# A change to a kernel

A Trainium2 kernel in raw Bass. Each change is traced through the code before it is run; then its result is given, and at the end why.

## The inputs

From the reference program:

~~~python
D_MODEL = 1024
BATCH = 1
SEQ = 256
DEPTH = 2
CHUNK = 64
N_MIXERS = 2
POOL_WINDOWS = (2, 4, 8, 16)
N_POOL_GROUPS = len(POOL_WINDOWS)
POOL_GROUP_DIM = D_MODEL // N_POOL_GROUPS
HEAD_DIM = 64
N_HEADS = D_MODEL // HEAD_DIM
Q_BLOCK = 128
D_FF_DENSE = ((8 * D_MODEL // 3 + 127) // 128) * 128
N_EXPERTS = 8
TOP_K = 2
D_FF_EXPERT = 7 * D_MODEL // 2
RMS_EPS = 1e-6
N_POOL_LAYERS = (DEPTH + 1) // 2
N_ATTN_LAYERS = DEPTH // 2
N_DENSE_LAYERS = (DEPTH + 1) // 2
N_MOE_LAYERS = DEPTH // 2
NEG_INF = -1e30
kernel_name = "hybrid_pool_fox_moe_trunk"
_drawn_inputs = setup_inputs
def setup_inputs(seed: int = 0) -> dict:
    key = jax.random.key(seed)
    ks = jax.random.split(key, 16)
    D, H = D_MODEL, N_HEADS
    def nrm(k, shape, fan_in):
        return jax.random.normal(k, shape, jnp.float32) * (fan_in ** -0.5)
    x = jax.random.normal(ks[0], (BATCH, SEQ, D), jnp.float32)
    norm_g = 1.0 + 0.05 * jax.random.normal(ks[1], (DEPTH, 4, D), jnp.float32)
    pool_w = nrm(ks[2], (N_POOL_LAYERS, N_POOL_GROUPS, POOL_GROUP_DIM, POOL_GROUP_DIM), POOL_GROUP_DIM)
    pool_scale = 1.0 + 0.1 * jax.random.normal(ks[3], (N_POOL_LAYERS, D), jnp.float32)
    attn_w_in = nrm(ks[4], (N_ATTN_LAYERS, D, 3 * D + H), D)
    attn_b_f = 3.0 + 0.5 * jax.random.normal(ks[5], (N_ATTN_LAYERS, H), jnp.float32)
    attn_w_out = nrm(ks[6], (N_ATTN_LAYERS, D, D), D)
    ffn_w_gate = nrm(ks[7], (N_DENSE_LAYERS, D, D_FF_DENSE), D)
    ffn_w_up = nrm(ks[8], (N_DENSE_LAYERS, D, D_FF_DENSE), D)
    ffn_w_down = nrm(ks[9], (N_DENSE_LAYERS, D_FF_DENSE, D), D_FF_DENSE)
    moe_w_router = nrm(ks[10], (N_MOE_LAYERS, D, N_EXPERTS), D)
    moe_w_gate = nrm(ks[11], (N_MOE_LAYERS, N_EXPERTS, D, D_FF_EXPERT), D)
    moe_w_up = nrm(ks[12], (N_MOE_LAYERS, N_EXPERTS, D, D_FF_EXPERT), D)
    moe_w_down = nrm(ks[13], (N_MOE_LAYERS, N_EXPERTS, D_FF_EXPERT, D), D_FF_EXPERT)
    return {"x": x, "norm_g": norm_g, "pool_w": pool_w, "pool_scale": pool_scale,
            "attn_w_in": attn_w_in, "attn_b_f": attn_b_f, "attn_w_out": attn_w_out,
            "ffn_w_gate": ffn_w_gate, "ffn_w_up": ffn_w_up, "ffn_w_down": ffn_w_down,
            "moe_w_router": moe_w_router, "moe_w_gate": moe_w_gate,
            "moe_w_up": moe_w_up, "moe_w_down": moe_w_down}
def setup_inputs(seed=0):
    import zlib
    import numpy as np
    out = dict(_drawn_inputs(seed))
    spreads = {}
    factors = {}
    for name, (base, spread) in spreads.items():
        noise = np.random.default_rng([zlib.crc32(name.encode()), seed]).standard_normal(out[name].shape)
        drawn = base * np.exp(spread * noise) if base else spread * noise
        out[name] = __import__('jax').numpy.asarray(drawn.astype(out[name].dtype))
    for name, factor in factors.items():
        out[name] = (out[name] * factor).astype(out[name].dtype)
    return out
~~~

## The kernel

This version passes the check below. Parts that the changes do not touch are left out, as marked.

~~~python
from contextlib import ExitStack
import numpy as np
import concourse.bass as bass
from concourse import mybir
P = 128
D = 1024
KB = D // P
T = 256
TB = T // P
HALF = 512
POOL_WINDOWS = (2, 4, 8, 16)
POOL_G = len(POOL_WINDOWS)
H = 16
HD = D // H
F_DENSE = 2816
FG = 256
N_FG = F_DENSE // FG
E = 8
# ... lines 19 to 25 left out
FFN_U0 = 1
V_U0 = FFN_U0 + 3 * N_FG
QK_U0 = V_U0 + 4
OUT_U0 = QK_U0 + H // 2
MOE_U0 = OUT_U0 + 4
ROUND_UNITS = 6 * N_EG
SELECT_STEPS = 11
X_ROUNDS = 3
C_IDENT = 0
C_TRI = 128
# ... lines 36 to 39 left out
C_ALL = 1024
# ... lines 41 to 44 left out
    for tb in range(TB):
        for i, to in enumerate((sel, sel2)):
# ... lines 47 to 49 left out
    for tb in range(TB):
# ... lines 51 to 57 left out
    for tb in range(TB):
# ... lines 59 to 66 left out
def trunk(nc, x_d, norm_g, pool_w, pool_scale, w_in, b_f, w_out, ffn_gate, ffn_up, ffn_down,
# ... lines 68 to 75 left out
    with ExitStack() as ctx:
        def sb(name, shape, dt=f32):
            return ctx.enter_context(nc.sbuf_tensor(name, shape, dt))
        def sem(name):
            return ctx.enter_context(nc.semaphore(name))
# ... lines 81 to 84 left out
        xn = sb("xn", [P, TB, D])
        h_hi = sb("h_hi", [P, KB, T], f32r)
        h_lo = sb("h_lo", [P, KB, T], f32r)
        with nc.sbuf_tensor("o_hi", [P, KB, T], f32r) as o_hi:
            pass
        y = sb("y", [P, TB, D])
        gain = sb("gain", [P, 2, D])
        consts = sb("consts", [P, C_ALL])
        sums = sb("sums", [P, 8, TB, 2])
        root_t = sb("root_t", [P, 5, TB])
        rstd = sb("rstd", [P, 8, TB])
        silu = sb("silu", [P, HALF])
        act = sb("act", [P, HALF])
        aT_hi = sb("aT_hi", [P, HALF], f32r)
        aT_lo = sb("aT_lo", [P, HALF], f32r)
# ... lines 100 to 107 stand in the diff
                return attn.enter_context(nc.sbuf_tensor(name, shape, dt))
            head_row = sa("head_row", [H, H, P])
            v = sa("v", [P, TB, D])
            qk = sa("qk", [P, 2 * T])
# ... lines 112 to 121 stand in the diff
            den = sa("den", [P, H // 2, 4])
            rden = sa("rden", [P, H // 2, 4])
        ye = sb("ye", [P, D])
        sel = sb("sel", [P, TB, P])
# ... lines 126 to 131 stand in the diff
        topf = sb("topf", [P, TB, 2])
        gate = sb("gate", [P, TB, 2])
        gtmp = sb("gtmp", [P, TB, 3])
# ... lines 135 to 145 left out
        bank = [ctx.enter_context(nc.psum_tensor(f"bank{i}", [P, HALF], f32)) for i in range(8)]
        ident = consts[:, C_IDENT:C_IDENT + P]
# ... lines 148 to 150 left out
        unit_used = sem("unit_used")
# ... lines 152 to 154 left out
        heads_in = sem("heads_in")
        small_in = sem("small_in")
        gain_first = [sem("gain_first0"), sem("gain_first1")]
        gain_in = [sem("gain_in0"), sem("gain_in1")]
        out_in = sem("out_in")
        sq_done = sem("sq_done")
        dve = sem("dve")
        xn_done = sem("xn_done")
        tr_done = sem("tr_done")
        h_hi_done = sem("h_hi_done")
# ... lines 165 to 170 stand in the diff
        aT_psum = sem("aT_psum")
        aT_hi_done = sem("aT_hi_done")
        aT_lo_done = sem("aT_lo_done")
        small_hi = sem("small_hi")
        small_lo = sem("small_lo")
        f_psum = sem("f_psum")
# ... lines 177 to 184 stand in the diff
        k_done = sem("k_done")
        s_psum = sem("s_psum")
        mx_done = sem("mx_done")
        exp_done = sem("exp_done")
        p_done = sem("p_done")
        pT_psum = sem("pT_psum")
        pT_done = sem("pT_done")
# ... lines 192 to 197 stand in the diff
        m_done = sem("m_done")
        rank_psum = sem("rank_psum")
        rtab_done = sem("rtab_done")
# ... lines 201 to 209 left out
        acc_done = sem("acc_done")
# ... lines 211 to 220 left out
        def u_gate(g):
            return FFN_U0 + (0 if g == 0 else 3 * g - 1 + 0)
        def u_up(g):
            return u_gate(g) + 1
        def u_down(g):
            return FFN_U0 + (3 * g + 4 if g < N_FG - 1 else 3 * g + 2)
        def j_gate(g):
            return 0 if g == 0 else 6 * g - 2
        def j_up(g):
# ... lines 230 to 235 stand in the diff
            if phase == 0:
                return t[:, 2 * b:2 * b + 2, :]
            return t[:, 4 * (b % 2):4 * (b % 2) + 4, (b // 2) * P:(b // 2 + 1) * P]
# ... lines 239 to 242 left out
        def _(sp):
            def rows(w, first, blocks, col, n):
                return w[first * P:(first + blocks) * P, col:col + n].rearrange("(b p) n -> p b n", p=P)
            def load(u, src, n):
                if u >= RAW_SLOTS:
                    sp.wait_ge(lo_ready, u - RAW_SLOTS + 1)
                sp.dma_start(part(raw, u % RAW_SLOTS, n), src).then_inc(raw_in[u % RAW_SLOTS], 16)
            for tb in range(TB):
                sp.dma_start(x[:, tb, :], x_d[0, tb * P:(tb + 1) * P, :]).then_inc(x_in[tb], 16)
# ... lines 252 to 260 stand in the diff
                    elif u == u_up(g):
                        load(u, rows(ffn_up[0], 0, KB, g * FG, FG), FG)
                    elif u == u_down(g):
# ... lines 264 to 295 left out
            rounds = sp.value_load(rtab_i[0:1, 0:1], min_val=E, max_val=E + X_ROUNDS)
# ... lines 297 to 305 left out
        def _(sc):
            def split_hi(slot, raw_slot, arrived, used):
                sc.wait_ge(raw_in[raw_slot], arrived)
                if used is not None:
                    sc.wait_ge(unit_used, used)
                nc.scalar.activation(w_hi[:, slot, :], raw[:, raw_slot, :], ACT.Copy).then_inc(hi_ready, 1)
            def hi(u):
# ... lines 313 to 328 stand in the diff
            for tb in range(TB):
                sc.wait_ge(x_in[tb], 16)
                squares(0, tb)
            hi(0)
# ... lines 333 to 343 stand in the diff
            def silu_group(q, used):
                sc.wait_ge(unit_used, used)
                if q is not None:
                    sc.wait_ge(act_done, q)
                nc.scalar.activation(silu[:, :], bank[0][:, :], ACT.Silu).then_inc(silu_done, 1)
            def aT_high(q):
                sc.wait_ge(aT_psum, q)
# ... lines 351 to 354 left out
            for g in range(N_FG):
                if g < N_FG - 1:
# ... lines 357 to 359 left out
                    if g > 0:
                        sc.wait_ge(unit_used, u_down(g - 1) + 1)
                    aT_high(g + 1)
                    hi(u_down(g) + 1)
                else:
                    hi(V_U0)
# ... lines 366 to 383 stand in the diff
                sc.wait_ge(unit_used, V_U0 + 2 * half + 2)
                for tb in range(TB):
                    nc.scalar.activation(v[:, tb, half * HALF:(half + 1) * HALF], bank[4 + 2 * half + tb][:, :],
                                         ACT.Copy).then_inc(v_done, 1)
# ... lines 388 to 398 left out
            for j in range(H // 2):
# ... lines 400 to 407 left out
                for i in range(2):
                    for b in range(TB):
                        sc.wait_ge(mx_done, 2 * j + i + 1)
                        nc.scalar.activation(logit[:, i, b * P:(2 * b + 1) * P], logit[:, i, b * P:(2 * b + 1) * P],
                                             ACT.Exp, bias=nmx[:, j, 2 * i + b:2 * i + b + 1],
                                             accum_out=den[:, j, 2 * i + b:2 * i + b + 1]).then_inc(exp_done, 1)
            pT_copy(H // 2 - 1)
# ... lines 415 to 427 stand in the diff
                sc.wait_ge(he_psum, r1)
                for i in range(2):
                    nc.scalar.activation(h_hi[:, 4 * i:4 * i + 4, 0:P], bank_blocks(3, 6 + i),
                                         ACT.Copy).then_inc(he_hi_done, 1)
            he_hi(1)
            sc.wait_ge(rtab_done, 1)
            rounds = sc.value_load(rtab_i[0:1, 0:1], min_val=E, max_val=E + X_ROUNDS)
            with sc.Fori(0, rounds) as r:
# ... lines 436 to 444 left out
                for g in range(N_EG):
# ... lines 446 to 457 left out
                    else:
                        hi_e(j_down(g))
                        hi_e(j_down(g) + 1)
                        sc.wait_ge(unit_used, used(j_down(g - 1) + 1))
# ... lines 462 to 464 left out
                he_hi(r + 2)
                sc.wait_ge(unit_used, used(ROUND_UNITS - 1))
                nc.scalar.activation(ye[:, 0:HALF], bank[4][:, :], ACT.Copy).then_inc(ye_act, 1)
# ... lines 468 to 478 stand in the diff
            def link(ins):
                steps[0] += 1
                ins.then_inc(dve, 1)
                ve.wait_ge(dve, steps[0])
            def split_lo(slot, raw_slot, ready):
                ve.wait_ge(hi_ready, ready)
                nc.vector.tensor_tensor(w_lo[:, slot, :], raw[:, raw_slot, :], w_hi[:, slot, :].bitcast(f32),
# ... lines 486 to 554 stand in the diff
                                        ALU.subtract).then_inc(small_lo, 1)
            def gated(q, used):
                ve.wait_ge(silu_done, q)
                ve.wait_ge(unit_used, used)
                ve.wait_ge(aT_psum, q - 1) if not isinstance(q, int) or q > 1 else None
                nc.vector.tensor_tensor(act[:, :], silu[:, :], bank[1][:, :], ALU.mult).then_inc(act_done, 1)
            def aT_low(q):
                ve.wait_ge(aT_hi_done, q)
# ... lines 563 to 566 left out
            for g in range(N_FG):
                if g < N_FG - 1:
# ... lines 569 to 572 left out
                    gated(g + 2, u_up(g + 1) + 1)
                else:
# ... lines 575 to 594 stand in the diff
            def out_lo(j):
                ve.wait_ge(o_hi_done, j + 1)
                nc.vector.tensor_tensor(o_lo[:, j, :], bank[6][:, 0:T], o_hi[:, j, :].bitcast(f32),
                                        ALU.subtract).then_inc(o_lo_done, 1)
            for j in range(H // 2):
                lo(QK_U0 + j + 2)
                ve.wait_ge(q_done, j + 1)
# ... lines 602 to 606 left out
                for i in range(2):
# ... lines 608 to 616 left out
                    nc.vector.tensor_scalar(nmx[:, j, 2 * i:2 * i + 2], mx[:, j, 2 * i:2 * i + 2], -1.0, None,
                                            ALU.mult).then_inc(mx_done, 1)
                for i in range(2):
                    ve.wait_ge(exp_done, 4 * j + 2 * i + 2)
                    link(nc.vector.reciprocal(rden[:, j, 2 * i:2 * i + 2], den[:, j, 2 * i:2 * i + 2]))
                    for b in range(TB):
                        lt = logit[:, i, b * P:(2 * b + 1) * P]
                        step = nc.vector.tensor_scalar(lt, lt, rden[:, j, 2 * i + b:2 * i + b + 1], None, ALU.mult)
                    step.then_inc(p_done, 1)
# ... lines 626 to 645 stand in the diff
            for tb in range(TB):
                step = nc.vector.max_index(topi[:, tb, :], top[:, tb, :], lg[:, tb, :])
            link(step)
            link(nc.vector.tensor_copy(topf[:, :, :], topi[:, :, 0:2]))
            nc.vector.tensor_tensor(gtmp[:, :, 0:1], top[:, :, 1:2], top[:, :, 0:1], ALU.subtract).then_inc(gap_done, 1)
# ... lines 651 to 696 left out
            with ve.Fori(0, rounds) as r:
# ... lines 698 to 724 left out
                nc.vector.tensor_copy(ye[:, HALF:D], bank[5][:, :]).then_inc(ye_dve, 1)
                with ve.If(r < rounds - 1):
                    lo_e(ROUND_UNITS + 1)
                ve.wait_ge(sc_psum, r + 1)
                ve.wait_ge(acc_done, r * 4 + 2)
                for tb in range(TB):
                    for half in range(2):
                        cols = slice(half * HALF, (half + 1) * HALF)
# ... lines 733 to 739 stand in the diff
            def three(out, a_hi, a_lo, b_hi, b_lo, first, last):
                mm(out, a_hi, b_hi, start=first, stop=False)
                mm(out, a_hi, b_lo, start=False, stop=False)
                return mm(out, a_lo, b_hi, start=False, stop=last)
            def weights(u, n):
# ... lines 745 to 759 stand in the diff
            for k in range(KB):
                at = bank[k // 2]
# ... lines 762 to 768 left out
            hi, lo = weights(0, FG)
            for tb in range(TB):
                tok = slice(tb * P, (tb + 1) * P)
                for g in range(POOL_G):
                    to = bank[4 + 2 * tb + g // 2][:, (g % 2) * FG:(g % 2 + 1) * FG]
                    for i in range(2):
                        k = 2 * g + i
# ... lines 776 to 800 stand in the diff
                    pe.wait_ge(silu_done, g + 1)
                    ffn_in(u_gate(g + 1), bank[0])
# ... lines 803 to 806 left out
                hi, lo = weights(u_down(g), D)
                for tb in range(TB):
                    for half in range(2):
                        cols = slice(half * HALF, (half + 1) * HALF)
                        for f in range(2):
                            tok = slice(f * T + tb * P, f * T + (tb + 1) * P)
                            step = three(bank[4 + 2 * tb + half][:, :], aT_hi[:, tok], aT_lo[:, tok],
                                         hi[:, f, cols], lo[:, f, cols], g == 0 and f == 0, g == N_FG - 1 and f == 1)
# ... lines 815 to 844 stand in the diff
                for i in range(2):
                    pe.wait_ge(p_done, 2 * j + i + 1)
# ... lines 847 to 850 left out
                    nc.tensor.transpose(bank[4 + i][:, 2 * P:3 * P], logit[:, i, 2 * P:3 * P], ident).then_inc(pT_psum, 1)
                if j > 0:
                    pe.wait_ge(o_lo_done, j)
                for i in range(2):
                    pe.wait_ge(pT_done, 2 * j + i + 1)
                    c = (2 * j + i) * HD
                    to = bank[6][i * HD:(i + 1) * HD, :]
# ... lines 858 to 860 left out
            for j in range(H // 2):
                hi, lo = weights(QK_U0 + j, T)
# ... lines 863 to 866 left out
                for i in range(2):
                    for k in range(KB):
                        cols = slice(i * P, (i + 1) * P)
# ... lines 870 to 876 left out
                for i in range(2):
# ... lines 878 to 880 left out
                    for b in range(TB):
                        to = bank[1 + i][:, b * P:b * P + (b + 1) * P]
                        mm(to, qk[h0:h0 + HD, b * P:(b + 1) * P], qk[h0:h0 + HD, T:T + (b + 1) * P],
                           start=True, stop=False)
                        step = mm(to, head_row[:, 2 * j + i, :], ncT[:, 0:(b + 1) * P], start=False, stop=True)
                    step.then_inc(s_psum, 1)
# ... lines 887 to 914 stand in the diff
            mm(bank[5][:, 0:E], before, mboth[:, 0, :], start=True, stop=True)
            mm(bank[5][:, E:2 * E], ones, mboth[:, 0, :], start=True, stop=False)
            mm(bank[5][:, E:2 * E], before, mboth[:, 1, :], start=False, stop=True)
            mm(bank[5][:, 2 * E:3 * E], ones, mboth[:, 0, :], start=True, stop=False)
            mm(bank[5][:, 2 * E:3 * E], ones, mboth[:, 1, :], start=False, stop=True).then_inc(rank_psum, 1)
# ... lines 920 to 928 left out
            rounds = pe.value_load(rtab_i[0:1, 0:1], min_val=E, max_val=E + X_ROUNDS)
            with pe.Fori(0, rounds) as r:
# ... lines 931 to 934 left out
                def expert_in(j, to):
                    for i in range(2):
                        hi, lo = weights_e(j + i, HALF)
# ... lines 938 to 952 left out
                for g in range(N_EG):
# ... lines 954 to 965 left out
                    for i in range(2):
                        hi, lo = weights_e(j_down(g) + i, D)
                        for half in range(2):
                            cols = slice(half * HALF, (half + 1) * HALF)
# ... lines 970 to 979 left out
                for tb in range(TB):
                    for half in range(2):
                        step = mm(bank[4 + 2 * tb + half][:, :], gselT[:, tb * P:(tb + 1) * P],
                                  ye[:, half * HALF:(half + 1) * HALF], start=True, stop=True)
# ... lines 984 to 1004 stand in the diff
                po.wait_ge(gT_psum, r + 1)
                po.wait_ge(sel_done, r + 1)
# ... lines 1007 to 1010 left out
def _constants():
# ... lines 1012 to 1021 left out
    tok = np.arange(T)
    bands = np.zeros((P, POOL_G, 3 * P), np.float32)
# ... lines 1024 to 1044 left out
~~~

## The check

Each version is built for the chip and then run in the instruction-level simulator with its race detector on. The run must end, and the outputs must be finite and agree with the reference within bounds. A version can fail by a data race, a semaphore race, a deadlock, NaN or inf, wrong values, a read of memory that it has not written, or a refusal by the build. The simulator fills memory that was never written with NaN and refuses most reads of bytes that still belong to an earlier tile.

## Change 1, to the kernel above

~~~diff
--- before.py
+++ after.py
@@ -100,8 +100,9 @@
         small_w = sb("small_w", [P, KB, H + E])
         wf2 = sb("wf2", [P, KB, 2 * H], f32r)
         wr2 = sb("wr2", [P, KB, 2 * E], f32r)
-        bf = sb("bf", [P, H])
-        with nc.sbuf_tensor("bands", [P, POOL_G, 3 * P], f32) as bands:
+        bf = sb("bf", [H, 1])
+        with nc.sbuf_tensor("bands", [P, POOL_G, 3 * P], f32) as bands, \
+                nc.sbuf_tensor("scale", [P, D], f32) as scale:
             pass
         with ExitStack() as attn:
             def sa(name, shape, dt=f32):
@@ -112,10 +113,9 @@
             logit = sa("logit", [P, 2, 3 * P])
             pT = sa("pT", [P, 2, 3 * P])
             o_lo = sa("o_lo", [P, KB, T], f32r)
-            fz = sa("fz", [P, TB, H])
-            fe = sa("fe", [P, TB, H])
-            fl = sa("fl", [P, TB, H])
-            logf = sa("logf", [P, TB, H])
+            fz = sa("fz", [H, T])
+            fe = sa("fe", [H, T])
+            fl = sa("fl", [H, T])
             ncT = sa("ncT", [H, T])
             mx = sa("mx", [P, H // 2, 4])
             nmx = sa("nmx", [P, H // 2, 4])
@@ -126,6 +126,7 @@
         gsel = sb("gsel", [P, TB, P])
         gselT = sb("gselT", [P, T])
         sel2 = sb("sel2", [P, TB, P])
+        lgT = sb("lgT", [E, T])
         lg = sb("lg", [P, TB, E])
         top = sb("top", [P, TB, 8])
         topi = sb("topi", [P, TB, 8], u32)
@@ -165,6 +166,8 @@
         h_lo_done = sem("h_lo_done")
         y0_psum = sem("y0_psum")
         y_done = sem("y_done")
+        scale_in = sem("scale_in")
+        yg_done = sem("yg_done")
         x_done = sem("x_done")
         silu_done = sem("silu_done")
         act_done = sem("act_done")
@@ -177,8 +180,6 @@
         fz_done = sem("fz_done")
         fe_done = sem("fe_done")
         fl_done = sem("fl_done")
-        logf_done = sem("logf_done")
-        c_psum = sem("c_psum")
         ncT_done = sem("ncT_done")
         v_done = sem("v_done")
         q_done = sem("q_done")
@@ -192,6 +193,8 @@
         o_psum = sem("o_psum")
         o_hi_done = sem("o_hi_done")
         o_lo_done = sem("o_lo_done")
+        lgT_psum = sem("lgT_psum")
+        lgT_done = sem("lgT_done")
         lg_psum = sem("lg_psum")
         gap_done = sem("gap_done")
         gexp_done = sem("gexp_done")
@@ -230,6 +233,15 @@
             return j_gate(g) + 2
         def j_down(g):
             return 6 * g + 8 if g < N_EG - 1 else 6 * g + 4
+        def sq_at(n, tb):
+            if n == 0:
+                return tb + 1
+            if n == 7:
+                return 20 + 2 * tb + 2
+            before, pre = 2 + 6 * ((n - 1) // 2), n % 2 == 0
+            if n in (3, 4):
+                return before + (4 + tb + 1 if pre else 2 * tb + 2)
+            return before + 3 * tb + (3 if pre else 2)
         def part(t, s, n):
             return t[:, s, :].rearrange("p (b n) -> p b n", n=n)
         def input_part(t, phase, b):
@@ -252,9 +264,17 @@
             sp.dma_start(gain[:, 0, :], norm_g[0, 0:1, :].to_broadcast([P, D])).then_inc(gain_first[0], 16)
             sp.dma_start(bands[:, :, :], bands_d).then_inc(bands_in, 16)
             load(0, pool_w[0].rearrange("g (b p) n -> p (g b) n", p=P), FG)
-            sp.dma_start(gain[:, 1, :], pool_scale.to_broadcast([P, D])).then_inc(gain_first[1], 16)
+            sp.dma_start(scale[:, :], pool_scale.to_broadcast([P, D])).then_inc(scale_in, 16)
+            sp.dma_start(gain[:, 1, :], norm_g[0, 1:2, :].to_broadcast([P, D])).then_inc(gain_first[1], 16)
             sp.dma_start(consts[:, :], consts_d).then_inc(consts_in, 16)
-            for u in range(FFN_U0, V_U0):
+            load(1, rows(ffn_gate[0], 0, KB, 0, FG), FG)
+            load(2, rows(ffn_up[0], 0, KB, 0, FG), FG)
+            sp.dma_start(small_w[:, :, 0:H],
+                         w_in[0, :, 3 * D:3 * D + H].rearrange("(k p) n -> p k n", p=P)).then_inc(small_in, 16)
+            sp.dma_start(small_w[:, :, H:H + E],
+                         w_router[0].rearrange("(k p) n -> p k n", p=P)).then_inc(small_in, 16)
+            sp.dma_start(bf[:, :], b_f.rearrange("o h -> h o")).then_inc(small_in, 16)
+            for u in range(FFN_U0 + 2, V_U0):
                 for g in range(N_FG):
                     if u == u_gate(g):
                         load(u, rows(ffn_gate[0], 0, KB, g * FG, FG), FG)
@@ -313,16 +333,25 @@
                 split_hi(u % SPLIT_SLOTS, u % RAW_SLOTS, landed[u],
                          u - SPLIT_SLOTS + 1 if u >= SPLIT_SLOTS else None)
             def squares(n, tb):
+                if n:
+                    sc.wait_ge(x_done, n - 2 + tb + 1)
                 nc.scalar.activation(xn[:, tb, :], x[:, tb, :], ACT.Square,
                                      accum_out=sums[:, n, tb, 0:1]).then_inc(sq_done, 1)
-            def post_squares(n, source, ready):
-                for tb in range(TB):
-                    sc.wait_ge(*ready[tb])
-                    for half in range(2):
-                        nc.scalar.activation(xn[:, tb, half * HALF:(half + 1) * HALF], source(tb, half),
-                                             ACT.Square, accum_out=sums[:, n, tb, half:half + 1]).then_inc(sq_done, 1)
-            def input_hi(phase):
-                for b in range(4):
+            def post_squares(n, tb, source, ready, squared, after=None):
+                sc.wait_ge(*ready)
+                for half in range(2):
+                    if half == 1 and after is not None:
+                        sc.wait_ge(yg_done, after)
+                    nc.scalar.activation(squared(tb, half), source(tb, half), ACT.Square,
+                                         accum_out=sums[:, n, tb, half:half + 1]).then_inc(sq_done, 1)
+            def in_xn(tb, half):
+                return xn[:, tb, half * HALF:(half + 1) * HALF]
+            def in_bank(tb, half):
+                return bank[2 * tb + half][:, :]
+            def in_y(tb, half):
+                return y[:, tb, half * HALF:(half + 1) * HALF]
+            def input_hi(phase, blocks=range(TB)):
+                for b in [2 * tb + i for tb in blocks for i in range(2)]:
                     sc.wait_ge(tr_done, 4 * phase + b + 1)
                     nc.scalar.activation(input_part(h_hi, phase, b), bank_blocks(phase, b),
                                          ACT.Copy).then_inc(h_hi_done, 1)
@@ -333,11 +362,12 @@
             input_hi(0)
             hi(1)
             hi(2)
-            post_squares(1, lambda tb, half: y[:, tb, half * HALF:(half + 1) * HALF], ((y_done, 2), (y_done, 4)))
-            for tb in range(TB):
-                sc.wait_ge(x_done, tb + 1)
-                squares(2, tb)
-            input_hi(1)
+            post_squares(1, 0, in_y, (y_done, 2), in_bank)
+            squares(2, 0)
+            post_squares(1, 1, in_y, (y_done, 4), in_bank)
+            input_hi(1, [0])
+            squares(2, 1)
+            input_hi(1, [1])
             sc.wait_ge(small_in, 48)
             nc.scalar.activation(wf2[:, :, 0:H], small_w[:, :, 0:H], ACT.Copy).then_inc(small_hi, 1)
             nc.scalar.activation(wr2[:, :, 0:E], small_w[:, :, H:H + E], ACT.Copy).then_inc(small_hi, 1)
@@ -366,18 +396,19 @@
                     sc.wait_ge(unit_used, u_down(g - 1) + 1)
                     aT_high(g + 1)
                     hi(V_U0 + 1)
-            post_squares(3, lambda tb, half: bank[4 + 2 * tb + half][:, :], ((y0_psum, 2), (unit_used, V_U0)))
-            for tb in range(TB):
-                sc.wait_ge(x_done, 2 + tb + 1)
-                squares(4, tb)
-            input_hi(2)
+            def ffn_out(tb, half):
+                return bank[4 + 2 * tb + half][:, :]
+            post_squares(3, 0, ffn_out, (y0_psum, 2), in_xn, after=3)
+            post_squares(3, 1, ffn_out, (unit_used, V_U0), in_xn)
+            squares(4, 0)
+            input_hi(2, [0])
+            squares(4, 1)
+            input_hi(2, [1])
             hi(V_U0 + 2)
             sc.wait_ge(fz_done, 1)
-            nc.scalar.activation(fe[:, :, :], fe[:, :, :], ACT.Exp, scale=-1.0).then_inc(fe_done, 1)
+            nc.scalar.activation(fe[:, :], fe[:, :], ACT.Exp, scale=-1.0).then_inc(fe_done, 1)
             sc.wait_ge(fe_done, 1)
-            nc.scalar.activation(fl[:, :, :], fe[:, :, :], ACT.Ln, bias=1.0).then_inc(fl_done, 1)
-            sc.wait_ge(c_psum, 1)
-            nc.scalar.activation(ncT[:, :], bank[3][0:H, 0:T], ACT.Copy, scale=-1.0).then_inc(ncT_done, 1)
+            nc.scalar.activation(fl[:, :], fe[:, :], ACT.Ln, bias=1.0).then_inc(fl_done, 1)
             hi(V_U0 + 3)
             hi(QK_U0)
             for half in range(2):
@@ -415,13 +446,16 @@
             out_hi(H // 2 - 1)
             for i in range(2):
                 hi(OUT_U0 + 2 + i)
-            post_squares(5, lambda tb, half: bank[(1, 2, 3, 7)[2 * tb + half]][:, :], ((y0_psum, 3), (unit_used, MOE_U0)))
-            for tb in range(TB):
-                sc.wait_ge(x_done, 4 + tb + 1)
-                squares(6, tb)
-            input_hi(3)
-            hi(MOE_U0)
-            hi(MOE_U0 + 1)
+            def attn_out(tb, half):
+                return bank[(1, 2, 3, 7)[2 * tb + half]][:, :]
+            post_squares(5, 0, attn_out, (y0_psum, 3), in_xn, after=7)
+            squares(6, 0)
+            post_squares(5, 1, attn_out, (unit_used, MOE_U0), in_xn, after=9)
+            input_hi(3, [0])
+            squares(6, 1)
+            input_hi(3, [1])
+            for j in range(2):
+                hi(MOE_U0 + j)
             sc.wait_ge(gap_done, 1)
             nc.scalar.activation(gtmp[:, :, 1:2], gtmp[:, :, 0:1], ACT.Exp).then_inc(gexp_done, 1)
             def he_hi(r1):
@@ -468,11 +502,7 @@
                 with sc.If(r < rounds - 1):
                     hi_e(ROUND_UNITS + 1)
             for tb in range(TB):
-                sc.wait_ge(acc_done, rounds * 4 + 2 * tb)
-                for half in range(2):
-                    cols = slice(half * HALF, (half + 1) * HALF)
-                    nc.scalar.activation(xn[:, tb, cols], y[:, tb, cols], ACT.Square,
-                                         accum_out=sums[:, 7, tb, half:half + 1]).then_inc(sq_done, 1)
+                post_squares(7, tb, in_y, (acc_done, rounds * 4 + 2 * tb), in_bank)
         @block.vector
         def _(ve):
             steps = [0]
@@ -486,69 +516,98 @@
                                         ALU.subtract).then_inc(lo_ready, 1)
             def lo(u):
                 split_lo(u % SPLIT_SLOTS, u % RAW_SLOTS, u + 1)
-            def root(n, tb, before):
-                m, m4, r, t, p = (root_t[:, i, tb:tb + 1] for i in range(5))
-                total = sums[:, n, tb, 0:1]
+            def root(n, first, blocks=1):
+                m, m4, r, t, p = (root_t[:, i, first:first + blocks] for i in range(5))
+                total = sums[:, n, first:first + blocks, 0]
+                ve.wait_ge(sq_done, sq_at(n, first + blocks - 1))
                 if n % 2:
-                    ve.wait_ge(sq_done, before + 2 * tb + 2)
-                    link(nc.vector.tensor_tensor(total, total, sums[:, n, tb, 1:2], ALU.add))
-                else:
-                    ve.wait_ge(sq_done, before + tb + 1)
+                    link(nc.vector.tensor_tensor(total, total, sums[:, n, first:first + blocks, 1], ALU.add))
                 nc.vector.tensor_scalar(m4, total, 0.25 / D, 0.25 * EPS, ALU.mult, ALU.add)
                 link(nc.vector.tensor_scalar(m, total, 1.0 / D, EPS, ALU.mult, ALU.add))
                 link(nc.vector.tensor_scalar(r.bitcast(i32), m.bitcast(i32), -0.5, float(0x5F3759DF),
                                              ALU.mult, ALU.add))
-                link(nc.vector.scalar_tensor_tensor(t, r, m, r, ALU.mult, ALU.mult))
-                link(nc.vector.scalar_tensor_tensor(r, t, -3.0, r, ALU.add, ALU.mult))
-                link(nc.vector.scalar_tensor_tensor(t, r, m4, r, ALU.mult, ALU.mult))
+                for scaled, op in ((m, "newton"), (m4, None)):
+                    if blocks == 1:
+                        link(nc.vector.scalar_tensor_tensor(t, r, scaled, r, ALU.mult, ALU.mult))
+                    else:
+                        link(nc.vector.tensor_tensor(t, r, r, ALU.mult))
+                        link(nc.vector.tensor_tensor(t, t, scaled, ALU.mult))
+                    if op:
+                        link(nc.vector.scalar_tensor_tensor(r, t, -3.0, r, ALU.add, ALU.mult))
                 link(nc.vector.tensor_scalar(p, t, -3.0 / 16, 5.0 / 8, ALU.mult, ALU.add))
                 link(nc.vector.tensor_tensor(p, p, t, ALU.mult))
-                link(nc.vector.scalar_tensor_tensor(rstd[:, n, tb:tb + 1], p, -15.0 / 16, r, ALU.add, ALU.mult))
-            def gain_landed(i):
-                if i < 2:
-                    ve.wait_ge(gain_first[i], 16)
+                link(nc.vector.scalar_tensor_tensor(rstd[:, n, first:first + blocks], p, -15.0 / 16, r,
+                                                    ALU.add, ALU.mult))
+            def gain_landed(n):
+                if n < 2:
+                    ve.wait_ge(gain_first[n], 16)
                 else:
-                    ve.wait_ge(gain_in[i % 2], 16 * (i // 2))
-            def norm_x(n, i):
-                for tb in range(TB):
-                    root(n, tb, 3 * n)
-                    if tb == 0:
-                        gain_landed(i)
-                    nc.vector.scalar_tensor_tensor(xn[:, tb, :], x[:, tb, :], rstd[:, n, tb:tb + 1],
-                                                   gain[:, i % 2, :], ALU.mult, ALU.mult).then_inc(xn_done, 1)
-            def add_normed(n, source, i):
-                for tb in range(TB):
-                    root(n, tb, 3 * n - 1)
-                    if tb == 0:
-                        gain_landed(i)
-                    for half in range(2):
-                        cols = slice(half * HALF, (half + 1) * HALF)
-                        step = nc.vector.scalar_tensor_tensor(y[:, tb, cols], source(tb, half), rstd[:, n, tb:tb + 1],
-                                                              gain[:, i % 2, cols], ALU.mult, ALU.mult)
-                    link(step)
-                    nc.vector.tensor_tensor(x[:, tb, :], x[:, tb, :], y[:, tb, :], ALU.add).then_inc(x_done, 1)
-            def input_lo(phase):
-                for b in range(4):
+                    ve.wait_ge(gain_in[n % 2], 16 * (n // 2))
+            def norm_x(n, tb):
+                gain_landed(n)
+                nc.vector.scalar_tensor_tensor(xn[:, tb, :], x[:, tb, :], rstd[:, n, tb:tb + 1],
+                                               gain[:, n % 2, :], ALU.mult, ALU.mult).then_inc(xn_done, 1)
+            def add_normed(n, tb, scaled):
+                nc.vector.scalar_tensor_tensor(x[:, tb, :], scaled[:, tb, :], rstd[:, n, tb:tb + 1], x[:, tb, :],
+                                               ALU.mult, ALU.add).then_inc(x_done, 1)
+            def scale_bank(n, tb, source, ready, beside):
+                gain_landed(n)
+                if beside:
+                    ve.wait_ge(*ready)
+                else:
+                    ve.wait_ge(sq_done, sq_at(n, tb))
+                for half in (1, 0):
+                    cols = slice(half * HALF, (half + 1) * HALF)
+                    if beside and half == 0:
+                        ve.wait_ge(sq_done, sq_at(n, tb) - 1)
+                    nc.vector.tensor_tensor(y[:, tb, cols], source(tb, half), gain[:, n % 2, cols],
+                                            ALU.mult).then_inc(yg_done, 1)
+                yg[0] += 2
+            def scaled_ready():
+                ve.wait_ge(yg_done, yg[0])
+            yg = [0]
+            def input_lo(phase, blocks=range(TB)):
+                for b in [2 * tb + i for tb in blocks for i in range(2)]:
                     ve.wait_ge(h_hi_done, 4 * phase + b + 1)
                     nc.vector.tensor_tensor(input_part(h_lo, phase, b), bank_blocks(phase, b),
                                             input_part(h_hi, phase, b).bitcast(f32),
                                             ALU.subtract).then_inc(h_lo_done, 1)
+            root(0, 0)
             norm_x(0, 0)
+            root(0, 1)
+            norm_x(0, 1)
             lo(0)
             input_lo(0)
             lo(1)
             lo(2)
-            gain_landed(1)
-            for tb in range(TB):
+            def pooled(tb):
                 ve.wait_ge(*((y0_psum, 1), (unit_used, 1))[tb])
                 for half in range(2):
                     cols = slice(half * HALF, (half + 1) * HALF)
-                    nc.vector.tensor_tensor(y[:, tb, cols], bank[4 + 2 * tb + half][:, :], gain[:, 1, cols],
+                    nc.vector.tensor_tensor(y[:, tb, cols], bank[4 + 2 * tb + half][:, :], scale[:, cols],
                                             ALU.mult).then_inc(y_done, 1)
-            ve.wait_ge(y_done, 4)
-            add_normed(1, lambda tb, half: y[:, tb, half * HALF:(half + 1) * HALF], 2)
-            norm_x(2, 3)
-            input_lo(1)
+            def pooled_gain(tb):
+                ve.wait_ge(y_done, 2 * tb + 2)
+                nc.vector.tensor_tensor(xn[:, tb, :], y[:, tb, :], gain[:, 1, :], ALU.mult).then_inc(yg_done, 1)
+                yg[0] += 1
+            ve.wait_ge(scale_in, 16)
+            pooled(0)
+            gain_landed(1)
+            pooled_gain(0)
+            root(1, 0)
+            scaled_ready()
+            add_normed(1, 0, xn)
+            pooled(1)
+            root(2, 0)
+            norm_x(2, 0)
+            pooled_gain(1)
+            root(1, 1)
+            input_lo(1, [0])
+            scaled_ready()
+            add_normed(1, 1, xn)
+            root(2, 1)
+            norm_x(2, 1)
+            input_lo(1, [1])
             for i, (wide, at, n) in enumerate(((wf2, 0, H), (wr2, H, E))):
                 ve.wait_ge(small_hi, i + 1)
                 nc.vector.tensor_tensor(wide[:, :, n:2 * n], small_w[:, :, at:at + n], wide[:, :, 0:n].bitcast(f32),
@@ -575,20 +634,31 @@
                     lo(V_U0)
                     aT_low(g + 1)
                     lo(V_U0 + 1)
-            add_normed(3, lambda tb, half: bank[4 + 2 * tb + half][:, :], 4)
-            norm_x(4, 5)
-            input_lo(2)
+            def ffn_out(tb, half):
+                return bank[4 + 2 * tb + half][:, :]
+            scale_bank(3, 0, ffn_out, (y0_psum, 2), True)
+            root(3, 0)
+            scaled_ready()
+            add_normed(3, 0, y)
+            scale_bank(3, 1, ffn_out, None, False)
+            root(4, 0)
+            norm_x(4, 0)
+            root(3, 1)
+            input_lo(2, [0])
+            scaled_ready()
+            add_normed(3, 1, y)
+            root(4, 1)
+            norm_x(4, 1)
+            input_lo(2, [1])
             ve.wait_ge(small_in, 48)
             ve.wait_ge(f_psum, 1)
-            for tb in range(TB):
-                link(nc.vector.tensor_tensor(fz[:, tb, :], bank[6][:, tb * 2 * H:tb * 2 * H + H], bf[:, :], ALU.add))
-                link(nc.vector.tensor_tensor(fz[:, tb, :], bank[6][:, tb * 2 * H + H:(tb + 1) * 2 * H],
-                                             fz[:, tb, :], ALU.add))
-            nc.vector.scalar_tensor_tensor(fe[:, :, :], fz[:, :, :], -1.0, fz[:, :, :], ALU.mult, ALU.max).then_inc(fz_done, 1)
+            link(nc.vector.tensor_scalar(fz[:, :], bank[2][0:H, 0:T], bf[:, 0:1], None, ALU.add))
+            nc.vector.scalar_tensor_tensor(fe[:, :], fz[:, :], -1.0, fz[:, :], ALU.mult, ALU.max).then_inc(fz_done, 1)
+            link(nc.vector.tensor_scalar(fz[:, :], fz[:, :], -1.0, 0.0, ALU.mult, ALU.max))
             lo(V_U0 + 2)
             ve.wait_ge(fl_done, 1)
-            nc.vector.scalar_tensor_tensor(logf[:, :, :], fz[:, :, :], 0.0, fl[:, :, :], ALU.min,
-                                           ALU.subtract).then_inc(logf_done, 1)
+            link(nc.vector.tensor_tensor(fz[:, :], fz[:, :], fl[:, :], ALU.add))
+            nc.vector.tensor_tensor_scan(ncT[:, :], fz[:, :], fz[:, :], 0.0, ALU.add, ALU.bypass).then_inc(ncT_done, 1)
             lo(V_U0 + 3)
             lo(QK_U0)
             lo(QK_U0 + 1)
@@ -626,20 +696,33 @@
             out_lo(H // 2 - 1)
             for i in range(2):
                 lo(OUT_U0 + 2 + i)
-            add_normed(5, lambda tb, half: bank[(1, 2, 3, 7)[2 * tb + half]][:, :], 6)
-            norm_x(6, 7)
-            input_lo(3)
-            lo(MOE_U0)
-            lo(MOE_U0 + 1)
+            def attn_out(tb, half):
+                return bank[(1, 2, 3, 7)[2 * tb + half]][:, :]
+            scale_bank(5, 0, attn_out, (y0_psum, 3), True)
+            root(5, 0)
+            scaled_ready()
+            add_normed(5, 0, y)
+            root(6, 0)
+            norm_x(6, 0)
+            scale_bank(5, 1, attn_out, (unit_used, MOE_U0), True)
+            root(5, 1)
+            scaled_ready()
+            add_normed(5, 1, y)
+            input_lo(3, [0])
+            root(6, 1)
+            norm_x(6, 1)
+            input_lo(3, [1])
+            for j in range(2):
+                lo(MOE_U0 + j)
             iota = consts[:, C_IOTA:C_IOTA + P]
             iota8 = consts[:, C_IOTA:C_IOTA + E]
             big, more, incl, shift, base = (ctab[:, i, :] for i in range(1, 6))
             nc.vector.memset(slots_step[:, :, :], float(P))
             link(nc.vector.tensor_scalar(base, iota8, float(P), None, ALU.mult))
+            ve.wait_ge(lgT_psum, 1)
+            nc.vector.tensor_copy(lgT[:, :], bank[4][0:E, 0:T]).then_inc(lgT_done, 1)
             ve.wait_ge(lg_psum, 1)
-            lg_ps = bank[4][:, 0:TB * 2 * E].rearrange("p (b i e) -> p b i e", b=TB, i=2)
-            link(nc.vector.tensor_copy(lg[:, :, :], lg_ps[:, :, 0, :]))
-            link(nc.vector.tensor_tensor(lg[:, :, :], lg_ps[:, :, 1, :], lg[:, :, :], ALU.add))
+            link(nc.vector.tensor_copy(lg[:, :, :], bank[5][:, 0:TB * E].rearrange("p (b e) -> p b e", e=E)))
             for tb in range(TB):
                 step = nc.vector.max(top[:, tb, :], lg[:, tb, :])
             link(step)
@@ -733,7 +816,14 @@
                         nc.vector.tensor_tensor(y[:, tb, cols], y[:, tb, cols], bank[4 + 2 * tb + half][:, :],
                                                 ALU.add).then_inc(acc_done, 1)
             ve.wait_ge(acc_done, rounds * 4 + 2)
-            add_normed(7, lambda tb, half: y[:, tb, half * HALF:(half + 1) * HALF], 8)
+            gain_landed(7)
+            for tb in range(TB):
+                nc.vector.tensor_tensor(xn[:, tb, :], y[:, tb, :], gain[:, 1, :], ALU.mult).then_inc(yg_done, 1)
+                yg[0] += 1
+            root(7, 0, TB)
+            scaled_ready()
+            for tb in range(TB):
+                add_normed(7, tb, xn)
         @block.tensor
         def _(pe):
             mm = nc.tensor.matmul
@@ -745,15 +835,19 @@
                 s = u % SPLIT_SLOTS
                 pe.wait_ge(lo_ready, u + 1)
                 return part(w_hi, s, n), part(w_lo, s, n)
-            def input_transposed(phase):
-                for tb in range(TB):
-                    pe.wait_ge(xn_done, 2 * phase + tb + 1)
-                    for i in range(2):
-                        for k in range(4):
-                            c = (4 * i + k) * P
-                            step = nc.tensor.transpose(bank[2 * tb + i][:, k * P:(k + 1) * P], xn[:, tb, c:c + P],
-                                                       ident)
-                        step.then_inc(tr_done, 1)
+            def input_transposed(phase, tb):
+                pe.wait_ge(xn_done, 2 * phase + tb + 1)
+                for i in range(2):
+                    for k in range(4):
+                        c = (4 * i + k) * P
+                        step = nc.tensor.transpose(bank[2 * tb + i][:, k * P:(k + 1) * P], xn[:, tb, c:c + P],
+                                                   ident)
+                    step.then_inc(tr_done, 1)
+            def three_t(to, wide, n):
+                for k in range(KB):
+                    step = three(to, wide[:, k, 0:n], wide[:, k, n:2 * n], h_hi[:, k, :], h_lo[:, k, :],
+                                 k == 0, k == KB - 1)
+                return step
             pe.wait_ge(bands_in, 16)
             for tb in range(TB):
                 pe.wait_ge(xn_done, tb + 1)
@@ -776,25 +870,26 @@
                         step = three(to, h_hi[:, k, tok], h_lo[:, k, tok], hi[:, k, :], lo[:, k, :], i == 0, i == 1)
                 step.then_inc((y0_psum, unit_used)[tb], 1)
             pe.wait_ge(consts_in, 16)
-            input_transposed(1)
-            def ffn_in(u, to):
+            def ffn_in(u, to, blocks=range(TB)):
                 hi, lo = weights(u, FG)
-                for tb in range(TB):
+                for tb in blocks:
                     tok = slice(tb * P, (tb + 1) * P)
-                    if u == u_gate(0):
-                        pe.wait_ge(h_lo_done, 4 + 2 * tb + 2)
                     for k in range(KB):
                         step = three(to[:, tb * FG:(tb + 1) * FG], h_hi[:, k, tok], h_lo[:, k, tok],
                                      hi[:, k, :], lo[:, k, :], k == 0, k == KB - 1)
-                step.then_inc(unit_used, 1)
+                if TB - 1 in blocks:
+                    step.then_inc(unit_used, 1)
             def transpose_act(q, sources):
                 pe.wait_ge(act_done, q)
                 pe.wait_ge(aT_lo_done, q - 1) if not isinstance(q, int) or q > 1 else None
                 for i, source in enumerate(sources):
                     step = nc.tensor.transpose(bank[2][:, i * P:(i + 1) * P], source, ident)
                 step.then_inc(aT_psum, 1)
-            ffn_in(u_gate(0), bank[0])
-            ffn_in(u_up(0), bank[1])
+            for tb in range(TB):
+                input_transposed(1, tb)
+                pe.wait_ge(h_lo_done, 4 + 2 * tb + 2)
+                ffn_in(u_gate(0), bank[0], [tb])
+                ffn_in(u_up(0), bank[1], [tb])
             pe.wait_ge(x_done, 2)
             for g in range(N_FG):
                 if g < N_FG - 1:
@@ -815,30 +910,23 @@
                     if g == N_FG - 1 and tb == 0:
                         step.then_inc(y0_psum, 1)
                 step.then_inc(unit_used, 1)
-            input_transposed(2)
-            pe.wait_ge(h_lo_done, 3 * 4)
-            pe.wait_ge(small_lo, 2)
-            for tb in range(TB):
-                tok = slice(tb * P, (tb + 1) * P)
-                for k in range(KB):
-                    mm(bank[6][:, tb * 2 * H:(tb + 1) * 2 * H], h_hi[:, k, tok], wf2[:, k, :], start=(k == 0), stop=False)
-                    step = mm(bank[6][:, tb * 2 * H:(tb + 1) * 2 * H], h_lo[:, k, tok], wf2[:, k, :],
-                              start=False, stop=(k == KB - 1))
-            step.then_inc(f_psum, 1)
-            def v_unit(i):
+            def v_unit(i, blocks=range(TB)):
                 hi, lo = weights(V_U0 + i, HALF)
-                for tb in range(TB):
+                for tb in blocks:
                     tok = slice(tb * P, (tb + 1) * P)
                     for k in range(4):
                         kb = 4 * (i % 2) + k
                         step = three(bank[4 + 2 * (i // 2) + tb][:, :], h_hi[:, kb, tok], h_lo[:, kb, tok],
                                      hi[:, k, :], lo[:, k, :], kb == 0, kb == KB - 1)
-                step.then_inc(unit_used, 1)
-            v_unit(0)
-            v_unit(1)
-            pe.wait_ge(logf_done, 1)
-            mm(bank[3][0:H, 0:T], logf[:, 0, :], consts[:, C_TRI:C_TRI + T], start=True, stop=False)
-            mm(bank[3][0:H, P:T], logf[:, 1, :], consts[:, C_TRI:C_TRI + P], start=False, stop=True).then_inc(c_psum, 1)
+                if TB - 1 in blocks:
+                    step.then_inc(unit_used, 1)
+            for tb in range(TB):
+                input_transposed(2, tb)
+                pe.wait_ge(h_lo_done, 2 * 4 + 2 * tb + 2)
+                v_unit(0, [tb])
+                v_unit(1, [tb])
+            pe.wait_ge(small_lo, 2)
+            three_t(bank[2][0:H, 0:T], wf2, H).then_inc(f_psum, 1)
             v_unit(2)
             v_unit(3)
             def head_outputs(j):
@@ -887,28 +975,26 @@
             head_outputs(H // 2 - 1)
             pe.wait_ge(o_lo_done, H // 2)
             pe.wait_ge(mx_done, H)
-            for w in range(4):
+            for w, tb in ((0, 0), (0, 1), (1, 0), (2, 0), (3, 0), (1, 1), (2, 1), (3, 1)):
                 hi, lo = weights(OUT_U0 + w, D)
-                for tb in range(TB):
-                    tok = slice(tb * P, (tb + 1) * P)
-                    for half in range(2):
-                        cols = slice(half * HALF, (half + 1) * HALF)
-                        for i in range(2):
-                            k = 2 * w + i
-                            step = three(bank[(1, 2, 3, 7)[2 * tb + half]][:, :], o_hi[:, k, tok], o_lo[:, k, tok],
-                                         hi[:, i, cols], lo[:, i, cols], k == 0, k == KB - 1)
-                    if w == 3 and tb == 0:
-                        step.then_inc(y0_psum, 1)
-                step.then_inc(unit_used, 1)
-            pe.wait_ge(x_done, 6)
-            input_transposed(3)
+                tok = slice(tb * P, (tb + 1) * P)
+                for half in range(2):
+                    cols = slice(half * HALF, (half + 1) * HALF)
+                    for i in range(2):
+                        k = 2 * w + i
+                        step = three(bank[(1, 2, 3, 7)[2 * tb + half]][:, :], o_hi[:, k, tok], o_lo[:, k, tok],
+                                     hi[:, i, cols], lo[:, i, cols], k == 0, k == KB - 1)
+                if w == 3 and tb == 0:
+                    step.then_inc(y0_psum, 1)
+                if tb == 1:
+                    step.then_inc(unit_used, 1)
+            for tb in range(TB):
+                input_transposed(3, tb)
             pe.wait_ge(h_lo_done, 4 * 4)
-            for tb in range(TB):
-                tok = slice(tb * P, (tb + 1) * P)
-                for k in range(KB):
-                    mm(bank[4][:, tb * 2 * E:(tb + 1) * 2 * E], h_hi[:, k, tok], wr2[:, k, :], start=(k == 0), stop=False)
-                    step = mm(bank[4][:, tb * 2 * E:(tb + 1) * 2 * E], h_lo[:, k, tok], wr2[:, k, :],
-                              start=False, stop=(k == KB - 1))
+            three_t(bank[4][0:E, 0:T], wr2, E).then_inc(lgT_psum, 1)
+            pe.wait_ge(lgT_done, 1)
+            for tb in range(TB):
+                step = nc.tensor.transpose(bank[5][:, tb * E:(tb + 1) * E], lgT[:, tb * P:(tb + 1) * P], ident[0:E, 0:E])
             step.then_inc(lg_psum, 1)
             pe.wait_ge(m_done, 1)
             ones, before = consts[:, C_ONES:C_ONES + P], consts[:, C_TRIS:C_TRIS + P]
@@ -984,21 +1070,14 @@
                 step.then_inc(sc_psum, 1)
         @block.gpsimd
         def _(po):
-            gains = [None, None] + [norm_g[n // 4, n % 4:n % 4 + 1, :] for n in range(1, 8)]
-            free = {2: (xn_done, 2), 3: (y_done, 4), 4: (x_done, 2), 5: (xn_done, 4), 6: (x_done, 4),
-                    7: (xn_done, 6), 8: (x_done, 6)}
-            def load_gain(i):
-                po.dma_start(gain[:, i % 2, :], gains[i].to_broadcast([P, D])).then_inc(gain_in[i % 2], 16)
-            po.dma_start(small_w[:, :, 0:H],
-                         w_in[0, :, 3 * D:3 * D + H].rearrange("(k p) n -> p k n", p=P)).then_inc(small_in, 16)
-            po.dma_start(small_w[:, :, H:H + E],
-                         w_router[0].rearrange("(k p) n -> p k n", p=P)).then_inc(small_in, 16)
-            po.dma_start(bf[:, :], b_f.to_broadcast([P, H])).then_inc(small_in, 16)
-            po.wait_ge(tr_done, 4)
-            po.dma_start(head_row[:, :, :], heads_d).then_inc(heads_in, 16)
-            for i in range(2, 9):
-                po.wait_ge(*free[i])
-                load_gain(i)
+            free = {2: (xn_done, 2), 3: (x_done, 2), 4: (xn_done, 4), 5: (x_done, 4), 6: (xn_done, 6), 7: (x_done, 6)}
+            for n in range(2, 8):
+                po.wait_ge(*free[n])
+                po.dma_start(gain[:, n % 2, :],
+                             norm_g[n // 4, n % 4:n % 4 + 1, :].to_broadcast([P, D])).then_inc(gain_in[n % 2], 16)
+                if n == 2:
+                    po.wait_ge(y_done, 4)
+                    po.dma_start(head_row[:, :, :], heads_d).then_inc(heads_in, 16)
             po.wait_ge(rtab_done, 1)
             rounds = po.value_load(rtab_i[0:1, 0:1], min_val=E, max_val=E + X_ROUNDS)
             with po.Fori(0, rounds) as r:
~~~

### Trace

1. Inventory, in diff order.
   - `bf` becomes [H, 1], and `scale` [P, D] is declared beside `bands` in the freed region.
   - `fz`, `fe` and `fl` become [H, T]; `logf` goes; `lgT` [E, T] is added.
   - Semaphores `scale_in`, `yg_done`, `lgT_psum` and `lgT_done` are added; `logf_done` and `c_psum` go.
   - `sq_at` gives square counts.
   - The sync queue gains the scale load, gain row 1 and the small loads; units 1 and 2 are pulled out of its loop, ahead of the small loads.
   - Scalar: squares, post-squares and `input_hi` are interleaved by token block; the forget gate is transposed.
   - Vector: `root` takes blocks; `scale_bank` writes `y` from PSUM; `pooled_gain` writes `xn`; a scan makes `ncT`.
   - Tensor: work is split by block; `three_t` uses banks 2 and 4; the output projection loop is reordered.
   - gpsimd: gains 2 to 7 and `head_row`.

2. Does the overlaid `scale` get overwritten too early? `bands` takes 4*384*4 = 6144 bytes and `scale` the next 4096. `head_row` takes the first 8192 bytes of that region and `v` the next 8192. The `head_row` DMA follows `po.wait_ge(y_done, 4)`, after every read of `scale` and of `bands`. `v` is written much later. Closed.

3. Do the gain rows match? Row 1 first holds n = 1 and is read by `pooled_gain`; n = 3 loads after `(x_done, 2)`, which follows both reads. Waits: n = 2 needs `gain_in[0]` 16, n = 3 needs `gain_in[1]` 16, n = 5 needs 32, n = 7 needs 48. Each reload follows the previous row's readers, so each count has one DMA in flight.

4. Do the loads keep their order? Units 1 and 2 are `u_gate(0)` and `u_up(0)`; the loop begins at 3 = `u_gate(1)`. Three DMAs still bring `small_in` to 48. `bf` is [16, 1] from 16 DRAM values, and is read as a [P, 1] scalar.

5. Square counts. Scalar order gives n=0: 1, 2; (1,0): 4; (2,0): 5; (1,1): 7; (2,1): 8; (3,0): 10; (3,1): 12; n=4: 13, 14; (5,0): 16; (6,0): 17; (5,1): 19; (6,1): 20; n=7: 22, 24. `sq_at(1,1)` = 2+3+2 = 7, `sq_at(4,0)` = 8+4+1 = 13, `sq_at(6,1)` = 14+3+3 = 20, `sq_at(7,1)` = 24. All agree.

6. `xn` and banks in phase 1. `pooled_gain(0)` writes `xn[:, 0]` after `y_done` 2, itself after `y0_psum` 1, when the tensor engine has finished that block. `squares(2, 0)` overwrites it after `x_done` 1, and `norm_x(2, 0)` after count 5. The post-squares write banks 0 and 1, then 2 and 3. The transposes of block 0 wait for `xn_done` 3, after square count 5; those of block 1 wait for 4, after count 8. PSUM destinations here are fp32, a 4-byte dtype, as the Trainium skill's PSUM page requires of the scalar engine's writes. No gap remains.

7. `yg_done`: phase 1 leaves 2. `scale_bank(3, 0)` writes half 1 at count 3, and scalar's half 1 waits `after=3`; the vector half 0 waits for `sq_at(3,0) - 1` = 9, scalar's half 0. So banks 4 and 5 never have both readers. `scale_bank(3, 1)` waits for 12 and leaves 6. Phase 5 yields 7 and 9, matching `after=7` and `after=9`.

8. Phase 2 on the tensor engine. `v_unit(0, [0])` writes bank 4 after `h_lo_done` 10, itself after `xn_done` 5, and bank 4's readers finished before that. Bank 5 follows at `h_lo_done` 12. `three_t` writes bank 2 after the same 12, so the transposed blocks have been read.

9. Forget gate: `fz` = z, `fe` = |z|, then `fz` = max(-z, 0), and after `fl`, `fz + fl` = softplus(-z) = -log f. The scan along the tokens adds it, giving the negative cumulative sum that `ncT` held. `link` separates each write of `fz` from the step that reads it, and `fe` is complete before `fz_done`. Partition 0..15 operands throughout. The values agree.

10. Output projection. The new order is `((0, 0), (0, 1), (1, 0), (2, 0), (3, 0), (1, 1), (2, 1), (3, 1))`. `y0_psum` reaches 3 at (3,0). Still to run are (1,1), (2,1), (3,1), which read `o_hi[:, k, tok]` with k = 2..7 and tokens 128..255.
    Who else owns those bytes? `o_hi` is made by `with nc.sbuf_tensor("o_hi", [P, KB, T], f32r) as o_hi: pass`, and the next allocation is `y = sb("y", [P, TB, D])`. Both take 8*256*4 = 2*1024*4 = 8192 bytes per partition, so `y` lies over `o_hi`.

11. When is `y` written in phase 5? `scale_bank(5, 0, attn_out, (y0_psum, 3), True)` runs `gain_landed(5)`, then `ve.wait_ge(*ready)` on `y0_psum` 3, then writes `y[:, 0, 512:1024]`, bytes 2048 to 4095. In `o_hi` that is k = 2 and k = 3. Step (1,1) reads `o_hi[:, 2, 128:256]`, bytes 2560 to 3071, and `o_hi[:, 3, 128:256]`, bytes 3584 to 4095, after `y0_psum` 3 has been posted. These overlap.

12. Does another wait order them? Gain 5 was loaded after `x_done` 4, long before. `o_lo_done` H//2 is a wait of the tensor engine, and says nothing of its later reads. `unit_used` for w = 1 comes only with (1,1), and `scale_bank(5, 0)` does not wait on it. Earlier vector `lo(OUT_U0 + 3)` requires only that scalar has split that unit, which needs at most an older `unit_used`. So a tensor read and a vector write of the same SBUF bytes have nothing between them.
    Did the old order have this? There every w ran both blocks, so at `y0_psum` 3 only w = 3, tb = 1 remained, reading k = 6, 7, bytes 6144 and up. `y[:, 0]` ends at 4095. The old layout was disjoint; the reorder breaks it.

13. Slot hang in the same loop? Units 1, 2 and 3 of OUT are all held before (1,1) frees one, so at least three split slots are needed. `SPLIT_SLOTS` is in lines left out; with three, `hi(OUT_U0 + 3)` waits for `unit_used` OUT_U0 + 1, which (0,1) posts. No hang can be claimed from the printed lines.

14. Remaining places. Block 1's `scale_bank` waits `(unit_used, MOE_U0)`, all projection reads done. Phase 3 transposes into banks 0 and 1 follow `xn_done` 7, after bank 1 was read; banks 2 and 3 follow 8. `lgT` is written before the transposes with `ident[0:E, 0:E]`, ordered by `lgT_done`. `root(7, 0, TB)` uses [P, 2] views and no pointer scalar. Those hold.

15. Weighing: the finding of steps 10 to 12 is an unordered overlap on every schedule, right where the vector engine starts as the tensor engine goes on reading. The hang depends on an unseen constant and would need fewer than three slots. The forecast is a data race on the bytes shared by `y[:, 0, 512:1024]` and `o_hi[:, 2:4, 128:256]`.

Verdict before the run: it fails with a data race (chance of passing: 5 in 100).

### Result

The version failed with a data race.

~~~text
RaceCondition: Single-core race (core 0)
WRITE(y) without proper synchronization with prior op READ(o_hi) which is PE instruction #2170, but this WRITE is only synchronized with PE instructions through #2168.
Prior Instruction I-5389 :  PE Matmult out=[dt.float32@bank3_set:[[512, 128], [1, 512]]] in=[dt.float32r@w_lo_set+4096:[[6144, 128], [1, 512]], dt.float32r@o_hi_set+640:[[2048, 128], [1, 128]]] start_tensor_calc=False stop_tensor_calc=False tile_size=(128, 128) tile_position=(0, 0) 
Current Instruction I-2504 : DVE TensorTensor wait:S[y0_psum]>=3 out=[dt.float32@y_set+512:[[2048, 128], [1, 512]]] in=[dt.float32@bank2_set:[[512, 128], [1, 512]], dt.float32@gain_set+1536:[[2048, 128], [1, 512]]] op=AluOpType.mult  update:S[yg_done]++1
~~~

## Trying a fix

Steps 10 to 12 found this. `o_hi_set+640` is k = 2, token 128, read by step (1,1) into `bank3`; the write at `y_set+512` waits only for `y0_psum` 3. (1,1) must precede the post at (3,0); (2,1) and (3,1) read beyond `y[:, 0]`.

~~~diff
--- before.py
+++ after.py
@@ -976,5 +976,5 @@
             pe.wait_ge(o_lo_done, H // 2)
             pe.wait_ge(mx_done, H)
-            for w, tb in ((0, 0), (0, 1), (1, 0), (2, 0), (3, 0), (1, 1), (2, 1), (3, 1)):
+            for w, tb in ((0, 0), (0, 1), (1, 0), (1, 1), (2, 0), (3, 0), (2, 1), (3, 1)):
                 hi, lo = weights(OUT_U0 + w, D)
                 tok = slice(tb * P, (tb + 1) * P)
~~~

At `y0_psum` 3 only k = 4 to 7 of `o_hi` remain to be read, bytes 4096 and up, while `y[:, 0]` ends at 4095. Block 1 of `y` still waits for `unit_used` MOE_U0. Each accumulation keeps its rising k, and `unit_used` still counts the units in order, now posting unit 1 sooner, so no wait grows. The remaining risk is a later fault in phase 3 or the last norm that this race hid, which seems small. Chance of passing: 88 in 100.

The patched version passed the check.

The run confirms the cure in the simulator; the patched version was not run on a chip. The forecast's "so no wait grows" is false: the waits for `y0_psum` 3 in `scale_bank(5, 0, ...)` and `post_squares(5, 0, ...)` now also cover (1, 1). That step of overlap is given up, while (2, 1) and (3, 1) may still run beside block 0's norm. The interleaving by token block stays otherwise.

## Why change 1 failed

The rule comes from the code's overlay and the message: a semaphore orders only the work before its increment. In the passing kernel every `w` ran both blocks, so at this signal only w = 3 of block 1 remained. Its reads of k = 6 and 7 lie outside `y[:, 0]`. A chip could be harmed too: the engines run independently, and the projection can read products in place of attention outputs (not run).

The trace in hindsight. Steps 10 to 12 decided it, and they hold.

Step 13 rested on the left-out `SPLIT_SLOTS`. The message supports three: the `w_lo` row is 6144 elements, each slot holds 2048, and unit 47 sits at offset 4096, slot 2. `hi(OUT_U0 + 3)` then needs `unit_used` 47, which (0, 1) posts. In the failing run the vector engine had passed its wait for `y0_psum` 3, which (3, 0) posts before (1, 1), so that order did not hang there. The patched version frees unit 47 before (2, 0) and (3, 0), and its run ended.

To carry over. When a loop is reordered so that a completion signal fires earlier, list the reads and writes still to come after it that no other wait orders. In SBUF, compare the bytes of those reads with whatever the waiter writes, and the bytes of those writes with whatever it reads or writes, including a buffer overlaid on the operand under another name; in PSUM, compare bank and quadrant between the two engines, reads against reads included.
